# A change to a kernel

A Trainium2 kernel in raw Bass. Each change is traced through the code before it is run; then its result is given, and at the end why.

## The inputs

From the reference program:

~~~python
D_MODEL = 1024
BATCH = 1
SEQ = 512
DEPTH = 2
CHUNK = 64
N_MIXERS = 3
DEEPNORM_ALPHA = (2 * DEPTH) ** 0.25
DEEPNORM_BETA = (8 * DEPTH) ** -0.25
LN_EPS = 1e-5
RMS_EPS = 1e-6
NEG_INF = -1e30
GLA_HEADS = 4
GLA_DK = D_MODEL // 2 // GLA_HEADS
GLA_DV = D_MODEL // GLA_HEADS
GLA_GATE_RANK = 16
GLA_TAU = 16.0
GLA_HK = GLA_HEADS * GLA_DK
GLA_HV = GLA_HEADS * GLA_DV
RPA_HEADS = 16
RPA_HEAD_DIM = D_MODEL // RPA_HEADS
RPA_LEFT_CHUNKS = 8
RPA_BAND = (RPA_LEFT_CHUNKS + 1) * CHUNK
RPA_MAX_REL = 128
MLA_HEADS = 8
MLA_NOPE = 128
MLA_ROPE = 64
MLA_V = 128
MLA_Q_RANK = 384
MLA_KV_RANK = 256
MLA_QK = MLA_NOPE + MLA_ROPE
ROPE_BASE = 10000.0
Q_BLOCK = 128
FFN_HIDDEN = -(-8 * D_MODEL // (3 * 256)) * 256
N_GLA = len(range(0, DEPTH, N_MIXERS))
N_RPA = len(range(1, DEPTH, N_MIXERS))
N_MLA = len(range(2, DEPTH, N_MIXERS))
kernel_name = "hybrid_gla_chunkrel_mla_deepnorm"
_drawn_inputs = setup_inputs
def setup_inputs(seed: int = 0) -> dict:
    key = jax.random.key(seed)
    ks = jax.random.split(key, 20)
    D = D_MODEL
    gla_cols = 2 * GLA_HK + 2 * GLA_HV + GLA_GATE_RANK
    mla_cols = MLA_Q_RANK + MLA_KV_RANK + MLA_ROPE
    return {
        "x": jax.random.normal(ks[0], (BATCH, SEQ, D), jnp.float32),
        "gla_w_in": _w(ks[1], (N_GLA, D, gla_cols), D),
        "gla_w_gate_up": _w(ks[2], (N_GLA, GLA_GATE_RANK, GLA_HK), GLA_GATE_RANK),
        "gla_b_gate": 0.1 * jax.random.normal(ks[3], (N_GLA, GLA_HK), jnp.float32),
        "gla_norm_g": 1.0 + 0.02 * jax.random.normal(ks[4], (N_GLA, GLA_HV), jnp.float32),
        "gla_w_out": _w(ks[5], (N_GLA, GLA_HV, D), GLA_HV, DEEPNORM_BETA),
        "rpa_w_in": _w(ks[6], (N_RPA, D, 3 * D), D),
        "rpa_rel_bias": 0.5 * jax.random.normal(ks[7], (N_RPA, RPA_HEADS, 2 * RPA_MAX_REL + 1), jnp.float32),
        "rpa_w_out": _w(ks[8], (N_RPA, D, D), D, DEEPNORM_BETA),
        "mla_w_in": _w(ks[9], (N_MLA, D, mla_cols), D),
        "mla_q_norm_g": 1.0 + 0.02 * jax.random.normal(ks[10], (N_MLA, MLA_Q_RANK), jnp.float32),
        "mla_kv_norm_g": 1.0 + 0.02 * jax.random.normal(ks[11], (N_MLA, MLA_KV_RANK), jnp.float32),
        "mla_w_uq": _w(ks[12], (N_MLA, MLA_Q_RANK, MLA_HEADS * MLA_QK), MLA_Q_RANK),
        "mla_w_ukv": _w(ks[13], (N_MLA, MLA_KV_RANK, MLA_HEADS * (MLA_NOPE + MLA_V)), MLA_KV_RANK),
        "mla_w_out": _w(ks[14], (N_MLA, MLA_HEADS * MLA_V, D), MLA_HEADS * MLA_V, DEEPNORM_BETA),
        "ffn_w_in": _w(ks[15], (DEPTH, D, 2 * FFN_HIDDEN), D),
        "ffn_w_out": _w(ks[16], (DEPTH, FFN_HIDDEN, D), FFN_HIDDEN, DEEPNORM_BETA),
        "ln_g": 1.0 + 0.02 * jax.random.normal(ks[17], (DEPTH, 2, D), jnp.float32),
        "ln_b": 0.02 * jax.random.normal(ks[18], (DEPTH, 2, D), jnp.float32),
    }
def setup_inputs(seed=0):
    import zlib
    import numpy as np
    out = dict(_drawn_inputs(seed))
    spreads = {}
    factors = {'gla_b_gate': 6.384, 'gla_norm_g': 8.0, 'rpa_rel_bias': 2.886}
    for name, (base, spread) in spreads.items():
        noise = np.random.default_rng([zlib.crc32(name.encode()), seed]).standard_normal(out[name].shape)
        drawn = base * np.exp(spread * noise) if base else spread * noise
        out[name] = __import__('jax').numpy.asarray(drawn.astype(out[name].dtype))
    for name, factor in factors.items():
        out[name] = (out[name] * factor).astype(out[name].dtype)
    return out
~~~

## The kernel

This version passes the check below. Parts that the changes do not touch are left out, as marked.

~~~python
from contextlib import ExitStack
import numpy as np
import concourse.bass as bass
from concourse import mybir
F32 = mybir.dt.float32
F32R = mybir.dt.float32r
I32 = mybir.dt.int32
ALU = mybir.AluOpType
ACT = mybir.ActivationFunctionType
AX = mybir.AxisListType
P = 128
D_MODEL = 1024
SEQ = 512
# ... lines 14 to 20 left out
KD = D_MODEL // P
TILES = SEQ // P
HALF = 512
CHUNKS = SEQ // CHUNK
GLA_HEADS = 4
GLA_DK = D_MODEL // 2 // GLA_HEADS
GLA_DV = D_MODEL // GLA_HEADS
GLA_RANK = 16
LOW = 32
GLA_TAU = 16.0
GLA_HK = GLA_HEADS * GLA_DK
GLA_HV = GLA_HEADS * GLA_DV
# ... lines 33 to 39 left out
SLAB = 1024
RING = 4
# ... lines 42 to 56 stand in the diff
RPA_KQ = RPA_V + KD
# ... lines 58 to 71 left out
def place_of(n):
    for b in (FFN_IN[0], FFN_IN[1]):
        if b <= n < b + TAIL:
            return n - TAIL
        if b - TAIL <= n < b:
            return n + TAIL
    return n
# ... lines 79 to 91 left out
def raw_tables():
    slots, full, before, held, count = [], [], [], {}, [0] * (RAWS + MORE_RAWS)
    for pair in range(SLABS // 2):
        slot = pair % RAWS
        for f in range(DEPTH):
            q = pair - FFN_OUT[f] // 2
            if 0 <= q < DOWN // 2:
                slot = q % (RAWS + MORE_RAWS)
# ... lines 100 to 107 left out
def build_program(nc, a):
    ctx = ExitStack()
    with ctx:
        place = [(nc.sbuf_base + 31) // 32 * 32]
        def sb_at(name, shape, dt, offset):
            return nc.alloc_sbuf_tensor_at("s_" + name, shape, dt, offset=offset)
# ... lines 114 to 120 left out
        def sem(name):
            return ctx.enter_context(nc.semaphore(name))
        raw = sb("raw", [P, RAWS, 2, SLAB])
        w_hi = sb("w_hi", [P, RING, SLAB], F32R)
        s1_sum = sb_at("s1_sum", [P, RING, SLAB], F32, place[0])
        w_lo = sb("w_lo", [P, RING, SLAB], F32R)
        t_hi_at = place[0]
# ... lines 128 to 133 stand in the diff
        region = place[0]
        act_a = sb("act_a", [P, KF, SEQ])
        place[0] += 4 * KF * SEQ
        region_end = place[0]
        gate_at = place[0]
# ... lines 139 to 177 left out
        KB = 1024
# ... lines 179 to 188 left out
        def w_parts(n, cols):
            if n in w_early:
                return w_early[n][0][:, cols], w_early[n][1][:, cols]
            return w_hi[:, n % RING, cols], w_lo[:, n % RING, cols]
        SLOTS, FULL, HELD = raw_tables()
        more_raw = sb_at("more_raw", [P, MORE_RAWS, 2, SLAB], F32, t_lo_at)
        def raw_pair(slot):
            return raw[:, slot, :, :] if slot < RAWS else more_raw[:, slot - RAWS, :, :]
# ... lines 197 to 211 left out
        def halves_at(name, shape, hi, lo):
            return {"hi": sb_at(name + "_hi", shape, F32R, hi), "lo": sb_at(name + "_lo", shape, F32R, lo),
                    "sum": sb_at(name + "_sum", shape, F32, lo)}
# ... lines 215 to 221 left out
        EARLY_TOKS, LATE_TOKS = slice(0, SEQ // 2), slice(SEQ // 2, SEQ)
        get, at = carve(region, region_end)
        g_v = get("g_v", [P, TILES, D_MODEL])
        g_q = get("g_q", [P, GLA_HEADS, SEQ])
        g_ki = get("g_ki", [P, GLA_HEADS, SEQ])
        g_ke = get("g_ke", [P, GLA_HEADS, SEQ])
        rg_at = at[0]
        g_rg = get("g_rg", [P, TILES, D_MODEL])
# ... lines 230 to 234 left out
        g_am = get("g_am", [P, 2, GLA_HEADS * P])
# ... lines 236 to 241 stand in the diff
        g_e = get("g_e", [P, GLA_HEADS, SEQ])
        g_c = get("g_c", [P, GLA_HEADS, SEQ])
        get, _ = carve(kt_at, region_end)
        w_up = get("w_up", [GLA_RANK, GLA_HK])
        g_part = get("g_part", [P, SEQ])
        low_rows = get("low_rows", [P, SEQ], F32R)
        up_rows = get("up_rows", [P, GLA_HK], F32R)
        norm_g = sb_at("norm_g", [P, D_MODEL], F32, gate_at)
# ... lines 250 to 265 left out
        bank = [ctx.enter_context(nc.psum_tensor(f"bank{i}", [P, HALF], F32)) for i in range(8)]
        raw_full = [sem(f"raw_full{i}") for i in range(RAWS + MORE_RAWS)]
# ... lines 268 to 271 left out
        lo_done = sem("lo_done")
        slab_done = sem("slab_done")
# ... lines 274 to 277 left out
        h_full = sem("h_full")
# ... lines 279 to 308 left out
        copied = [sem(f"copied{n}") for n in range(2)]
# ... lines 310 to 337 stand in the diff
        ke_out = sem("ke_out")
# ... lines 339 to 381 left out
        GLA_Y_BANKS = [(4, 5), (2, 3), (4, 5), (0, 1)]
# ... lines 383 to 389 stand in the diff
        X_BLOCKS = [(slice(2, 3), slice(3, 4)), (slice(4, 6),), (slice(6, 8),)]
        SUM_BANKS = [{"a": (0, 1), "e": 4, "f": 5, "g": 3}, {"a": (6, 7), "e": 4, "f": 5, "g": 3}]
        DOWN_BANKS = [{"x": (6, 7), "y": (4, 5), "z": (0, 1), "w": (2, 3)}, {"x": (0, 1), "y": (4, 5), "z": (6, 7), "w": (2, 3)}]
        INTO = ("x", "z", "y", "x", "y", "x", "w")
        TAIL_FROM = JF - (2 * TAIL - 1)
        SOURCES = (("down", 0), ("down", 2), ("sums", 0), ("sums", 1), ("down", 3), ("sums", 2), ("sums", 3))
        SUM_STEPS = ((0, "down", 0), (0, "down", 1), (1, "sums", 0), (1, "down", 3),
                     (2, "down", 1), (2, "down", 3), (3, "sums", 1), (3, "down", 2))
        SUM_READY = {2: 2, 3: 4, 5: 6, 6: 8}
# ... lines 399 to 401 left out
        def blocks_of(n0, j):
            slot = (n0 + 2 * j) % RING
# ... lines 404 to 409 left out
        def parts_of(j):
            first, second = slice(0, SEQ // 2), slice(SEQ // 2, SEQ)
# ... lines 412 to 446 left out
        def _(sp):
            def load_pair(pair, slot):
                sp.dma_start(raw[:, slot, :, :], a["stream"][pair]).then_inc(raw_full[slot], 16)
            for i, (of_slab, j, cols) in enumerate(FIRST):
                if of_slab:
                    sp.dma_start(raw[:, 0, 0, cols], a["stream"][0][:, 0, cols]).then_inc(first_full[i], 16)
            sp.dma_start(raw[:, 0, 1, :], a["stream"][0][:, 1, :]).then_inc(raw_full[0], 16)
            sp.wait_ge(first_full[3], 16)
            load_pair(1, 1)
            sp.dma_start(wg_raw[:, :, :], a["w_gate_down"]).then_inc(small_full, 16)
            sp.dma_start(w_up[:, :], a["w_gate_up"]).then_inc(small_full, 16)
            sp.dma_start(b_gate[:, :], a["b_gate"]).then_inc(small_full, 16)
            for pair in range(RAWS, SLABS // 2):
                slot, n = SLOTS[pair], place_of(2 * pair)
                f = down_layer(n)
# ... lines 462 to 467 stand in the diff
                for p, j, blocks, at in down_runs(2 * (n - FFN_OUT[f])):
                    if slot >= RAWS:
                        sp.wait_ge(slab_done, FFN_OUT[f])
                    if p in SUM_READY:
                        sp.wait_ge(summed[f], 16 * SUM_READY[p])
                    array, which = SOURCES[p]
                    sp.dma_start(raw_pair(slot).rearrange("p a c -> p (a c)")[:, at * HALF:(at + blocks) * HALF],
                                 a[array][f, which, :, j * HALF:(j + blocks) * HALF]).then_inc(raw_full[slot], 16)
            for t in range(TILES - 1):
                sp.wait_ge(normed[3], t + 1)
                sp.dma_start(a["out"][t * P:(t + 1) * P, :], h[:, t, :]).then_inc(out_full, 16)
            for half in range(2):
                sp.wait_ge(normed[3], TILES + half)
                cols = slice(half * HALF, (half + 1) * HALF)
                sp.dma_start(a["out"][(TILES - 1) * P:, cols], h[:, TILES - 1, cols]).then_inc(out_full, 16)
            sp.wait_ge(out_full, 16 * (TILES + 1))
        @block.scalar
        def _(act):
            def split_hi(n):
                if n >= SLABS:
                    return
                pair = place_of(n) // 2
                act.wait_ge(raw_full[SLOTS[pair]], FULL[pair])
                before = n - 2 * RING if early_of(n - RING) is not None else n - RING
                if early_of(n) is not None:
                    if n < RPA_V:
                        act.wait_ge(inter_done, TILES - 1)
                    elif n < RPA_KQ:
                        act.wait_ge(op_lo[0], lo_parts_until(PRODUCTS - 1, 1))
                    else:
                        if early_of(n) == 0:
                            act.wait_ge(s_done, UNITS - PAIR_UNITS)
                        elif early_of(n) == 1:
                            act.wait_ge(s_done, UNITS)
                        elif early_of(n) == 2:
                            act.wait_ge(s_biased, UNITS)
                        else:
                            act.wait_ge(o_lo, RPA_PAIRS // 2)
                elif n >= RING:
                    act.wait_ge(slab_done, before + 1)
                cols, new = split_of(n)
                nc.scalar.activation(w_parts(n, cols)[0], raw_pair(SLOTS[pair])[:, n % 2, cols], ACT.Copy).then_inc(hi_done, new)
# ... lines 510 to 516 left out
            def load_gb(n):
                if n > 0:
                    act.wait_ge(normed[n - 1], TILES)
                act.dma_start(ln_gb[:, :, :], a["ln_gb"][n].partition_broadcast(P)).then_inc(gb_full, 16)
            def token_major(which, n0, bank_of, copy_out):
                for half in range(2):
                    for k in range(KD // 2):
                        n = n0 + half * (KD // 2) + k
                        split_hi(n + RING)
                    for t in range(TILES):
                        if t < TILES - 1:
                            act.wait_ge(tok_done[which], half * (TILES - 1) + t + 1)
                        else:
                            act.wait_ge(slab_done, n0 + (half + 1) * (KD // 2))
                        copy_out(half, t, bank[bank_of(half, t)]).then_inc(tok_out[which], 1)
# ... lines 532 to 709 left out
            for i in range(3):
                act.dma_start(x_t[:, 2 * i + 2:2 * i + 4, :], a["x_t"][:, 2 * i + 2:2 * i + 4, :]).then_inc(x_full[i], 16)
            for i, (of_slab, j, cols) in enumerate(FIRST):
                if of_slab:
                    act.wait_ge(first_full[i], 16)
                    nc.scalar.activation(w_hi[:, 0, cols], raw[:, 0, 0, cols], ACT.Copy).then_inc(first_hi, 1)
            act.wait_ge(first_hi, len(FIRST) // 2)
            for i in range(3):
# ... lines 718 to 720 left out
                for chunks in X_BLOCKS[i]:
                    nc.scalar.activation(t_hi[:, chunks, :], x_t[:, chunks, :], ACT.Copy).then_inc(x_hi, 1)
                if i > 0:
# ... lines 724 to 743 stand in the diff
            act.wait_ge(abs_done, GLA_HEADS)
# ... lines 745 to 773 stand in the diff
                    act.wait_ge(upd_done, t - 1)
                nc.scalar.activation(g_kt[:, t % 2, :], bank[5][:, :], ACT.Copy).then_inc(ke_out, 1)
# ... lines 776 to 967 left out
        def _(pool):
# ... lines 969 to 973 left out
            def split_lo(n):
                place = place_of(n)
                cols, new = split_of(n)
                hi, lo = w_parts(n, cols)
                pool.wait_ge(hi_done, place + 1)
                nc.gpsimd.tensor_tensor(lo, raw_pair(SLOTS[place // 2])[:, n % 2, cols], hi.bitcast(F32), ALU.subtract).then_inc(lo_done, new)
# ... lines 980 to 994 left out
            def block_sum(f, step):
                to, array, which = SUM_STEPS[step]
# ... lines 997 to 1002 left out
            def feed_forward(f, n0):
                def form_a22_low(i, j):
                    _, up_at, slot = blocks_of(n0, j)
# ... lines 1006 to 1025 left out
            nc.gpsimd.affine_select(out=causal[:, :, :], in_=causal[:, :, :], compare_op=ALU.is_ge, fill=0.0, base=0,
                                    pattern=[[0, GLA_HEADS], [1, P]], channel_multiplier=-1).then_inc(consts, 1)
# ... lines 1028 to 1050 stand in the diff
                nc.gpsimd.tensor_tensor(rstd_o[:, t, :], var_eps_o[:, t, :], minus_half[:, :], ALU.pow).then_inc(o_rstd, 1)
            for n in range(FFN_IN[0], FFN_IN[0] + TAIL):
                split_lo(n)
            out_projection(GLA_OUT, 0)
# ... lines 1055 to 1057 left out
            pool.wait_ge(lo_done, RPA_V + 1)
# ... lines 1059 to 1094 left out
        def _(dve):
# ... lines 1096 to 1100 left out
            def split_low(n):
                place = place_of(n)
                cols, new = split_of(n)
                hi, lo = w_parts(n, cols)
                dve.wait_ge(hi_done, place + 1)
                dve.wait_ge(lo_done, place)
                nc.vector.tensor_tensor(lo, raw_pair(SLOTS[place // 2])[:, n % 2, cols], hi.bitcast(F32), ALU.subtract).then_inc(lo_done, new)
# ... lines 1108 to 1355 left out
                    nc.vector.tensor_tensor(w_s32[j]["sum"][:, 0, :], raw[:, slot, 0, 0:HALF], raw[:, slot, 1, 0:HALF],
                                            ALU.subtract).then_inc(w_summed[f], 1)
# ... lines 1358 to 1362 left out
                    nc.vector.tensor_tensor(w_s32[j]["sum"][:, 1, :], s1_sum[:, up_at, 0:HALF], raw[:, slot, 0, 0:HALF],
                                            ALU.subtract).then_inc(w_summed[f], 1)
                    dve.wait_ge(w_summed[f], i * 8 + (4 * j + 3))
                    nc.vector.tensor_tensor(w_s4[j]["sum"][:, :], raw[:, slot, 0, HALF:], w_s32[j]["sum"][:, 1, :],
                                            ALU.subtract).then_inc(w_summed[f], 1)
# ... lines 1368 to 1375 left out
                    nc.vector.tensor_tensor(w_s32[j]["lo"][:, :, :], w_s32[j]["sum"][:, :, :], w_s32[j]["hi"][:, :, :].bitcast(F32),
                                            ALU.subtract).then_inc(form_lo[f], 1)
# ... lines 1378 to 1384 left out
                    nc.vector.tensor_tensor(w_s4[j]["lo"][:, :], w_s4[j]["sum"][:, :], w_s4[j]["hi"][:, :].bitcast(F32),
                                            ALU.subtract).then_inc(form_lo[f], 1)
# ... lines 1387 to 1439 left out
                    nc.vector.tensor_tensor(x_sums[name]["lo"][:, :, :], x_sums[name]["sum"][:, :, :],
                                            x_sums[name]["hi"][:, :, :].bitcast(F32), ALU.subtract).then_inc(x_sum_lo[f], 1)
# ... lines 1442 to 1479 left out
            def slab_low(n):
                dve.wait_ge(hi_done, n + 1)
                nc.vector.tensor_tensor(w_lo[:, n, :], raw[:, n // 2, n % 2, :], w_hi[:, n, :].bitcast(F32),
                                        ALU.subtract).then_inc(lo_done, 2 if n == 1 else 1)
            for i in range(3):
                if i == 0:
                    slab_low(1)
                for j, chunks in enumerate(X_BLOCKS[i]):
                    dve.wait_ge(x_hi, (i + 1 if i else j) + 1)
                    nc.vector.tensor_tensor(t_lo[:, chunks, :], x_t[:, chunks, :], t_hi[:, chunks, :].bitcast(F32),
                                            ALU.subtract).then_inc(x_lo, 1)
                if i > 0:
                    slab_low(i + 1)
# ... lines 1493 to 1514 stand in the diff
                    dve.wait_ge(x_lo, 4)
                    dve.wait_ge(first_by_dve, 6)
                nc.vector.tensor_scalar(g_c[:, hd, :], bank[hd][:, :], b_gate[:, hd:hd + 1], 0.0, ALU.add, ALU.min).then_inc(min_done, 1)
            dve.wait_ge(min_done, GLA_HEADS)
# ... lines 1519 to 1521 left out
            for hd in range(GLA_HEADS):
                nc.vector.tensor_tensor_scan(g_c[:, hd, :], keep[:, :], g_c[:, hd, :], 0.0, ALU.mult, ALU.add).then_inc(cum_done, 1)
            dve.wait_ge(cum_done, GLA_HEADS)
# ... lines 1525 to 1554 stand in the diff
                    dve.wait_ge(intra_done, t - 1)
# ... lines 1556 to 1746 left out
        def _(pe):
            def three(out, l_hi, l_lo, r_hi, r_lo, start, stop, skip=False):
                nc.tensor.matmul(out, l_hi, r_hi, start=start, stop=False, skip_group_check=skip)
                nc.tensor.matmul(out, l_hi, r_lo, start=False, stop=False, skip_group_check=skip)
                return nc.tensor.matmul(out, l_lo, r_hi, start=False, stop=stop, skip_group_check=skip)
# ... lines 1752 to 1867 left out
            def feed_forward(f, n0, ln):
# ... lines 1869 to 1891 left out
                def x_block(half, toks):
                    ks = slice(half * KD // 2, (half + 1) * KD // 2)
# ... lines 1894 to 1896 left out
                def pair(i, j, first):
# ... lines 1898 to 1925 left out
                    product(out_g, a22, x_block(0, LATE_TOKS), True).then_inc(multiplied[f], 1)
                    pe.wait_ge(form_lo[f], i * 8 + (4 * j + 4))
                    pe.wait_ge(copied[f], i * 6 + (3 * j + 3))
                    product(out_a, s4, x_block(1, LATE_TOKS), False).then_inc(slab_done, 2)
# ... lines 1930 to 1935 left out
            for _ in range(WARM):
# ... lines 1937 to 1971 stand in the diff
                    if hd == GLA_HEADS - 1:
                        last.then_inc(ke_turned, 1)
            def gla_scores(t, heads=range(GLA_HEADS)):
                toks = slice(t * P, (t + 1) * P)
                for hd in heads:
                    last = nc.tensor.matmul(bank[4][:, hd * P:(hd + 1) * P], g_ki[:, hd, toks], g_q[:, hd, toks],
                                            start=True, stop=True)
                    if hd == GLA_HEADS - 1:
                        last.then_inc(sc_done, 1)
# ... lines 1981 to 1998 left out
            def turn_y(t):
                pe.wait_ge(y_done, t + 1)
# ... lines 2001 to 2012 stand in the diff
                    if t >= 1:
# ... lines 2014 to 2018 left out
                    gla_scores(t + 1)
                else:
# ... lines 2021 to 2026 stand in the diff
                if t >= 1:
# ... lines 2028 to 2163 left out
            PIECES = {0: (0, 6), 2: (0, 3), 3: (0, 7)}
            FIRST_PIECES = {0: (0, 5), 2: (1, 4), 3: (0, 6)}
# ... lines 2166 to 2183 left out
            for r, (p, tiles) in enumerate(ROUNDS):
                for t in tiles:
                    scores(p, t)
                beside, behind = (FIRST_PIECES if p == 0 else PIECES)[tiles[0]]
# ... lines 2188 to 2234 left out
def _rows(w):
    return w.reshape(-1, P, SLAB)
def _token_major(w):
    return w.reshape(KD // 2, 2, P, 2, HALF).transpose(3, 0, 2, 1, 4).reshape(KD, P, SLAB)
def _paired(x, y):
    return np.stack([x, y], axis=1).reshape(-1, P, SLAB)
def kernel(x, gla_w_in, gla_w_gate_up, gla_b_gate, gla_norm_g, gla_w_out,
# ... lines 2242 to 2247 left out
    g_in = np.asarray(gla_w_in)[0]
    q_end, k_end = GLA_HK, 2 * GLA_HK
    v_end, r_end = k_end + GLA_HV, k_end + 2 * GLA_HV
    r_in = np.asarray(rpa_w_in)[0]
    ffn_in, ffn_out = np.asarray(ffn_w_in), np.asarray(ffn_w_out)
# ... lines 2253 to 2261 stand in the diff
        + ffn(1))
    assert stream.shape == (SLABS, P, SLAB)
    stream = stream[np.argsort([place_of(n) for n in range(SLABS)])]
    rel = np.asarray(rpa_rel_bias)[0]
    last = rel[:, 2 * RPA_MAX_REL:]
    arrays = {
# ... lines 2268 to 2273 stand in the diff
        "w_gate_up": np.ascontiguousarray(np.asarray(gla_w_gate_up)[0]),
        "b_gate": np.ascontiguousarray(np.asarray(gla_b_gate)[0].reshape(GLA_HEADS, P).T),
        "norm_g": np.ascontiguousarray(np.asarray(gla_norm_g)[0]),
        "rel_bias": np.ascontiguousarray(np.concatenate([rel, np.repeat(last, BIAS_ROW - rel.shape[1], axis=1)], axis=1)[:, ::-1]),
        "far_bias": np.ascontiguousarray(last[:, 0]),
        "ln_gb": np.ascontiguousarray(np.stack([np.asarray(ln_g), np.asarray(ln_b)], axis=2).reshape(2 * DEPTH, 2, D_MODEL)),
    }
    nc = bacc.Bacc("TRN2", target_bir_lowering=False, num_devices=1)
# ... lines 2282 to 2287 stand in the diff
    return r.results[0]["out"].reshape(1, SEQ, D_MODEL)
~~~

## The check

Each version is built for the chip and then run in the instruction-level simulator with its race detector on. The run must end, and the outputs must be finite and agree with the reference within bounds. A version can fail by a data race, a semaphore race, a deadlock, NaN or inf, wrong values, a read of memory that it has not written, or a refusal by the build. The simulator fills memory that was never written with NaN and refuses most reads of bytes that still belong to an earlier tile.

## Change 1, to the kernel above

~~~diff
--- before.py
+++ after.py
@@ -42,15 +42,16 @@
 RAWS = 2
 MORE_RAWS = 2
 GLA_V = 0
-GLA_R = GLA_V + KD
-GLA_QK = GLA_R + KD
-GLA_OUT = GLA_QK + 2 * GLA_HEADS
+GLA_QK = GLA_V + KD
+GLA_R = GLA_QK + 2 * GLA_HEADS
+GLA_OUT = GLA_R + 2 * 7
 FFN_IN = [GLA_OUT + KD, 0]
 JF = KF // 2
 PRODUCTS = 7
 BLOCKS = PRODUCTS * JF
 DOWN = -(-BLOCKS // 4) * 2
 SUM_BYTES = JF * HALF
+R_SUM_BYTES = KD // 2 * HALF
 LAST_SLAB = BLOCKS // 2
 FFN_OUT = [FFN_IN[0] + 2 * KF, 0]
 RPA_V = FFN_OUT[0] + DOWN
@@ -128,6 +129,7 @@
         t_hi = sb("t_hi", [P, KD, SEQ], F32R)
         t_lo_at = place[0]
         t_lo = sb("t_lo", [P, KD, SEQ], F32R)
+        h_at = place[0]
         h = sb("h", [P, TILES, D_MODEL])
         gb_at = place[0]
         ln_gb = sb("ln_gb", [P, 2, D_MODEL])
@@ -236,6 +238,9 @@
         get, _ = carve(rg_at, region_end)
         wg = get("wg", [P, KD, P], F32R)
         wg_raw = get("wg_raw", [P, KD, GLA_RANK])
+        qk_raw = sb_at("qk_raw", [P, 2, 2, SEQ], F32, rg_at)
+        r_ops = [halves_at(f"r_op{i}", [P, KD // 2, SEQ // 2], at_, at_ + 4 * KB)
+                 for i, at_ in enumerate((h_at, h_at + 8 * KB, gb_at))]
         get, _ = carve(on_at, region_end)
         x_t = get("x_t", [P, KD, SEQ])
         get, _ = carve(on_at, region_end)
@@ -310,28 +315,29 @@
         combined = [sem(f"combined{n}") for n in range(2)]
         gated = [sem(f"gated{n}") for n in range(2)]
         half_prod = [sem(f"half_prod{n}") for n in range(2)]
-        tok_done = [sem(f"tok_done{n}") for n in range(3)]
+        tok_done = {n: sem(f"tok_done{n}") for n in (0, 2)}
         tok_out = [sem(f"tok_out{n}") for n in range(3)]
-        wg_hi_done = sem("wg_hi_done")
-        wg_lo_done = sem("wg_lo_done")
-        up_hi_done = sem("up_hi_done")
-        up_lo_done = sem("up_lo_done")
+        rows_hi = sem("rows_hi")
+        rows_lo = sem("rows_lo")
         low_done = sem("low_done")
         low_part = sem("low_part")
         low_sum = sem("low_sum")
-        low_hi_done = sem("low_hi_done")
-        low_lo_done = sem("low_lo_done")
         up_done = sem("up_done")
         abs_done = sem("abs_done")
         min_done = sem("min_done")
         log_done = sem("log_done")
         cum_done = sem("cum_done")
-        centred_cum = sem("centred_cum")
-        ends_done = sem("ends_done")
-        rest_done = sem("rest_done")
+        gate_steps = sem("gate_steps")
         exps_done = sem("exps_done")
         rg_done = sem("rg_done")
+        qk_copied = sem("qk_copied")
         qk_scaled = sem("qk_scaled")
+        r_blocks = sem("r_blocks")
+        r_op_sum = sem("r_op_sum")
+        r_op_hi = sem("r_op_hi")
+        r_op_lo = sem("r_op_lo")
+        r_copied = sem("r_copied")
+        r_merged = sem("r_merged")
         zeroed = sem("zeroed")
         am_zeroed = sem("am_zeroed")
         ke_turned = sem("ke_turned")
@@ -383,7 +389,9 @@
         GLA_O_BANKS = [(2, 3), (0, 1), (2, 3), (0, 1)]
         GLA_U_BANKS = (6, 7)
         MIDDLE = P // 2 - 1
-        EARLY_R = 3
+        EARLY_QK = 3
+        R_BANKS = {"x": (0, 1), "y": (4, 5), "z": (6, 7), "w": (2, 3)}
+        R_QUARTERS = ((0, 0), (1, 0), (0, 1), (1, 1), (2, 1), (3, 1), (2, 0), (3, 0))
         KE_TOKENS = SEQ - P
         FIRST = [(True, 0, slice(0, HALF)), (False, 0, slice(0, SEQ)),
                  (True, 1, slice(HALF, SLAB)), (False, 1, slice(0, SEQ))]
@@ -462,6 +470,13 @@
                 if HELD[pair] is not None:
                     sp.wait_ge(hi_done, 2 * HELD[pair] + 2)
                     sp.wait_ge(lo_done, 2 * HELD[pair] + 2)
+                if GLA_R <= n < GLA_OUT:
+                    p = (n - GLA_R) // 2
+                    if p in SUM_READY:
+                        sp.wait_ge(r_blocks, 16 * SUM_READY[p])
+                    array, which = SOURCES[p]
+                    sp.dma_start(raw_pair(slot).rearrange("p a c -> p (a c)"), a["r_" + array][which]).then_inc(raw_full[slot], 16)
+                    continue
                 if f is None:
                     sp.dma_start(raw_pair(slot), a["stream"][pair]).then_inc(raw_full[slot], 16)
                     continue
@@ -724,20 +739,21 @@
                     split_hi(i + 1)
             act.wait_ge(small_full, 48)
             act.wait_ge(zeroed, 3)
-            nc.scalar.activation(wg[:, :, 0:GLA_RANK], wg_raw[:, :, :], ACT.Copy).then_inc(wg_hi_done, 1)
+            nc.scalar.activation(wg[:, :, 0:GLA_RANK], wg_raw[:, :, :], ACT.Copy).then_inc(rows_hi, 1)
             for group in (0, 2):
-                nc.scalar.activation(up_rows[group * LOW:group * LOW + GLA_RANK, :], w_up[:, :], ACT.Copy).then_inc(up_hi_done, 1)
+                nc.scalar.activation(up_rows[group * LOW:group * LOW + GLA_RANK, :], w_up[:, :], ACT.Copy).then_inc(rows_hi, 1)
             token_major(0, GLA_V, lambda half, t: 4 * half + t, lambda half, t, b: nc.scalar.activation(
                 g_v[:, t, half * HALF:(half + 1) * HALF], b[:, :], ACT.Copy))
             act.dma_start(norm_g[:, :], a["norm_g"].partition_broadcast(P)).then_inc(norm_full, 16)
-            act.dma_start(h[:, :, :], a["x"].rearrange("(t p) d -> p t d", p=P)).then_inc(h_full, 16)
-            load_gb(0)
+            for i in range(3):
+                act.wait_ge(r_op_sum, i + 1)
+                nc.scalar.activation(r_ops[i]["hi"][:, :, :], r_ops[i]["sum"][:, :, :], ACT.Copy).then_inc(r_op_hi, 1)
             act.wait_ge(low_done, 1)
             nc.scalar.activation(g_part[LOW:LOW + GLA_RANK, :], bank[0][0:GLA_RANK, :], ACT.Copy).then_inc(low_part, 1)
             act.wait_ge(low_sum, 1)
             for group in (0, 1):
                 nc.scalar.activation(low_rows[group * LOW:group * LOW + GLA_RANK, :], g_part[0:GLA_RANK, :],
-                                     ACT.Copy).then_inc(low_hi_done, 1)
+                                     ACT.Copy).then_inc(rows_hi, 1)
             for hd in range(GLA_HEADS):
                 act.wait_ge(up_done, hd + 1)
                 nc.scalar.activation(g_e[:, hd, :], bank[hd][:, :], ACT.Abs, bias=b_gate[:, hd:hd + 1]).then_inc(abs_done, 1)
@@ -745,29 +761,71 @@
             nc.scalar.activation(g_e[:, :, :], g_e[:, :, :], ACT.Exp, scale=-1.0).then_inc(act_step, 1)
             act.wait_ge(act_step, 1)
             nc.scalar.activation(g_e[:, :, :], g_e[:, :, :], ACT.Ln, bias=1.0).then_inc(log_done, 1)
-            for n in range(GLA_R, GLA_R + EARLY_R):
+            def copy_qk(hd, is_k):
+                act.wait_ge(slab_done, GLA_QK + 2 * hd + is_k + 1)
+                nc.scalar.activation(qk_raw[:, hd, is_k, :], bank[4 + 2 * hd + is_k][:, :], ACT.Copy).then_inc(qk_copied, 1)
+            for n in range(GLA_QK, GLA_QK + EARLY_QK):
                 split_hi(n + RING)
-            act.wait_ge(centred_cum, 1)
+            for hd in range(2):
+                for is_k in range(2):
+                    copy_qk(hd, is_k)
+            split_hi(GLA_QK + EARLY_QK + RING)
+            act.wait_ge(gate_steps, 1)
             nc.scalar.activation(g_q[:, :, :], g_e[:, :, :], ACT.Exp, scale=1.0 / GLA_TAU).then_inc(exps_done, 1)
             nc.scalar.activation(g_ki[:, :, :], g_e[:, :, :], ACT.Exp, scale=-1.0 / GLA_TAU).then_inc(exps_done, 1)
-            act.wait_ge(ends_done, 1)
+            act.wait_ge(gate_steps, 2)
             nc.scalar.activation(decay[:, :, :], ends[:, :, :], ACT.Exp, scale=1.0 / GLA_TAU).then_inc(exps_done, 1)
-            act.wait_ge(rest_done, 1)
+            act.wait_ge(gate_steps, 3)
             nc.scalar.activation(g_ke[:, :, 0:KE_TOKENS], g_c[:, :, 0:KE_TOKENS], ACT.Exp, scale=1.0 / GLA_TAU).then_inc(exps_done, 1)
-            for half in range(2):
-                for k in range(KD // 2):
-                    n = GLA_R + half * (KD // 2) + k
-                    if n >= GLA_R + EARLY_R:
-                        split_hi(n + RING)
-                for t in range(TILES):
-                    if t < TILES - 1:
-                        act.wait_ge(tok_done[1], half * (TILES - 1) + t + 1)
-                    else:
-                        act.wait_ge(slab_done, GLA_R + (half + 1) * (KD // 2))
-                    nc.scalar.activation(g_rg[:, t, half * HALF:(half + 1) * HALF],
-                                         bank[4 - 4 * half + t][:, :], ACT.Silu).then_inc(tok_out[1], 1)
-            for n in range(GLA_QK, GLA_OUT - 1):
-                split_hi(n + RING)
+            def r_split(first, end):
+                for slab in range(first, end):
+                    split_hi(GLA_R + slab)
+            def r_done(p):
+                act.wait_ge(slab_done, GLA_R + 2 * p + 2)
+            def r_copy(b, quarter):
+                t, half = R_QUARTERS[quarter]
+                nc.scalar.activation(g_rg[:, t, half * HALF:(half + 1) * HALF], bank[R_BANKS[b][t % 2]][:, :],
+                                     ACT.Copy).then_inc(r_copied, 1)
+            def r_silu(quarter):
+                t, half = R_QUARTERS[quarter]
+                act.wait_ge(r_merged, quarter + 1)
+                nc.scalar.activation(g_rg[:, t, half * HALF:(half + 1) * HALF], g_rg[:, t, half * HALF:(half + 1) * HALF],
+                                     ACT.Silu).then_inc(tok_out[1], 1)
+            r_split(0, 5)
+            r_done(0)
+            act.wait_ge(qk_scaled, 6)
+            r_copy("x", 0)
+            r_copy("x", 1)
+            r_split(5, 8)
+            r_silu(0)
+            r_silu(1)
+            r_split(8, 9)
+            r_done(2)
+            act.wait_ge(r_op_sum, 4)
+            nc.scalar.activation(r_ops[0]["hi"][:, :, :], g_rg[:, 2:4, 0:HALF].rearrange("p t (k c) -> p t k c", k=2),
+                                 ACT.Copy).then_inc(r_op_hi, 1)
+            r_copy("y", 4)
+            r_copy("y", 5)
+            r_split(9, 11)
+            r_done(3)
+            r_copy("x", 2)
+            r_copy("x", 3)
+            r_split(11, 14)
+            for n in range(GLA_OUT, GLA_OUT + 2):
+                split_hi(n)
+            r_silu(2)
+            r_silu(3)
+            r_done(5)
+            act.dma_start(h[:, :, :], a["x"].rearrange("(t p) d -> p t d", p=P)).then_inc(h_full, 16)
+            load_gb(0)
+            act.wait_ge(r_op_lo, 4)
+            r_copy("x", 6)
+            r_copy("x", 7)
+            r_silu(4)
+            r_silu(5)
+            split_hi(GLA_OUT + 2)
+            r_silu(6)
+            r_silu(7)
             def ke_tile_out(t):
                 act.wait_ge(ke_turned, t + 1)
                 if t >= 2:
@@ -1028,23 +1086,27 @@
             pool.wait_ge(consts, 6)
             nc.gpsimd.memset(keep[:, :].rearrange("p (t i) -> p t i", i=P)[:, :, 0:1], 0.0).then_inc(consts, 1)
             pool.wait_ge(lo_done, RING)
+            def r_block_sum(step):
+                to, array, which = SUM_STEPS[step]
+                if step:
+                    pool.wait_ge(r_blocks, 16 * step)
+                if step % 2:
+                    nc.gpsimd.dma_start(a["r_sums"][to], a["r_" + array][which], accum_op=ALU.add,
+                                        max_dma_last_dim=R_SUM_BYTES).then_inc(r_blocks, 16)
+                else:
+                    nc.gpsimd.dma_start(a["r_sums"][to], a["r_" + array][which], max_dma_last_dim=R_SUM_BYTES).then_inc(r_blocks, 16)
             for n in range(GLA_V, GLA_R):
                 split_lo(n + RING)
+                if n % 2 == 1:
+                    r_block_sum(n // 2)
             pool.wait_ge(norm_full, 16)
-            for k in range(KD // 2):
-                split_lo(GLA_R + k + RING)
-            for half in range(2):
-                for t in range(TILES):
-                    if half == 0 and t == 2:
-                        split_lo(GLA_R + KD // 2 + RING)
-                    cols = slice(half * HALF, (half + 1) * HALF)
-                    pool.wait_ge(tok_out[1], half * TILES + t + 1)
-                    nc.gpsimd.tensor_tensor(g_rg[:, t, cols], g_rg[:, t, cols], norm_g[:, cols], ALU.mult).then_inc(rg_done, 1)
-                if half == 0:
-                    for k in range(1, KD // 2):
-                        split_lo(GLA_R + KD // 2 + k + RING)
-            for n in range(GLA_QK, GLA_OUT):
-                split_lo(n + RING)
+            pool.wait_ge(lo_done, GLA_OUT)
+            for quarter, (t, half) in enumerate(R_QUARTERS):
+                cols = slice(half * HALF, (half + 1) * HALF)
+                pool.wait_ge(tok_out[1], quarter + 1)
+                nc.gpsimd.tensor_tensor(g_rg[:, t, cols], g_rg[:, t, cols], norm_g[:, cols], ALU.mult).then_inc(rg_done, 1)
+                if quarter % 2 == 1:
+                    split_lo(GLA_OUT + quarter // 2)
             for t in range(TILES):
                 pool.wait_ge(o_stats, t + 1)
                 own(nc.gpsimd.tensor_scalar(var_eps_o[:, t, :], mv_o[:, t, :, 1], LN_EPS, None, ALU.add))
@@ -1493,22 +1555,42 @@
             nc.vector.memset(wg[:, :, :].bitcast(F32), 0.0).then_inc(zeroed, 1)
             nc.vector.memset(low_rows[:, :].bitcast(F32), 0.0).then_inc(zeroed, 1)
             nc.vector.memset(up_rows[:, :].bitcast(F32), 0.0).then_inc(zeroed, 1)
-            dve.wait_ge(wg_hi_done, 1)
+            dve.wait_ge(rows_hi, 1)
             dve.wait_ge(zeroed, 3)
             nc.vector.tensor_tensor(wg[:, :, LOW:LOW + GLA_RANK], wg_raw[:, :, :], wg[:, :, 0:GLA_RANK].bitcast(F32),
-                                    ALU.subtract).then_inc(wg_lo_done, 1)
-            dve.wait_ge(up_hi_done, 2)
+                                    ALU.subtract).then_inc(rows_lo, 1)
+            dve.wait_ge(rows_hi, 3)
             for group in (1, 3):
                 nc.vector.tensor_tensor(up_rows[group * LOW:group * LOW + GLA_RANK, :], w_up[:, :],
-                                        up_rows[0:GLA_RANK, :].bitcast(F32), ALU.subtract).then_inc(up_lo_done, 1)
+                                        up_rows[0:GLA_RANK, :].bitcast(F32), ALU.subtract).then_inc(rows_lo, 1)
+            def x_half(second_k, toks):
+                return x_t[:, second_k * (KD // 2):(second_k + 1) * (KD // 2), toks]
+            r1, r2, r4 = (r_ops[i]["sum"][:, :, :] for i in range(3))
+            nc.vector.tensor_tensor(r1, x_half(0, LATE_TOKS), x_half(1, LATE_TOKS), ALU.subtract).then_inc(r_op_sum, 1)
+            dve.wait_ge(r_op_sum, 1)
+            nc.vector.tensor_tensor(r2, r1, x_half(0, EARLY_TOKS), ALU.subtract).then_inc(r_op_sum, 1)
+            dve.wait_ge(r_op_sum, 2)
+            nc.vector.tensor_tensor(r4, r2, x_half(1, EARLY_TOKS), ALU.add).then_inc(r_op_sum, 1)
+            for t in range(2):
+                ks = slice(2 * t, 2 * t + 2)
+                last = nc.vector.tensor_tensor(g_rg[:, 2 + t, 0:HALF].rearrange("p (k c) -> p k c", k=2), x_t[:, ks, EARLY_TOKS],
+                                               x_t[:, ks, LATE_TOKS], ALU.subtract)
+            last.then_inc(r_op_sum, 1)
+            dve.wait_ge(r_op_sum, 4)
+            def r_op_low(i, src):
+                nc.vector.tensor_tensor(r_ops[i]["lo"][:, :, :], src, r_ops[i]["hi"][:, :, :].bitcast(F32),
+                                        ALU.subtract).then_inc(r_op_lo, 1)
+            for i in range(3):
+                dve.wait_ge(r_op_hi, i + 1)
+                r_op_low(i, r_ops[i]["sum"][:, :, :])
             dve.wait_ge(low_part, 1)
             nc.vector.tensor_tensor(g_part[0:GLA_RANK, :], bank[0][LOW:LOW + GLA_RANK, :], g_part[LOW:LOW + GLA_RANK, :],
                                     ALU.add).then_inc(low_sum, 1)
             dve.wait_ge(low_sum, 1)
-            dve.wait_ge(low_hi_done, 2)
+            dve.wait_ge(rows_hi, 5)
             for group in (2, 3):
                 nc.vector.tensor_tensor(low_rows[group * LOW:group * LOW + GLA_RANK, :], g_part[0:GLA_RANK, :],
-                                        low_rows[0:GLA_RANK, :].bitcast(F32), ALU.subtract).then_inc(low_lo_done, 1)
+                                        low_rows[0:GLA_RANK, :].bitcast(F32), ALU.subtract).then_inc(rows_lo, 1)
             for hd in range(GLA_HEADS):
                 dve.wait_ge(abs_done, hd + 1)
                 if hd == 0:
@@ -1525,30 +1607,63 @@
             cum = g_c[:, :, :].rearrange("p h (t i) -> p (h t) i", i=P)
             nc.vector.tensor_tensor(g_e[:, :, :].rearrange("p h (t i) -> p (h t) i", i=P), cum,
                                     cum[:, :, MIDDLE:MIDDLE + 1].to_broadcast([P, GLA_HEADS * TILES, P]),
-                                    ALU.subtract).then_inc(centred_cum, 1)
-            dve.wait_ge(centred_cum, 1)
+                                    ALU.subtract).then_inc(gate_steps, 1)
+            dve.wait_ge(gate_steps, 1)
             nc.vector.tensor_tensor(ends[:, :, :], g_e[:, :, :].rearrange("p h (t i) -> p h t i", i=P)[:, :, 0:TILES - 1, P - 1],
                                     g_c[:, :, :].rearrange("p h (t i) -> p h t i", i=P)[:, :, 1:TILES, MIDDLE],
-                                    ALU.add).then_inc(ends_done, 1)
-            dve.wait_ge(ends_done, 1)
+                                    ALU.add).then_inc(gate_steps, 1)
+            dve.wait_ge(gate_steps, 2)
             for hd in range(GLA_HEADS):
                 last = nc.vector.tensor_tensor(g_c[:, hd, 0:KE_TOKENS].rearrange("p (t i) -> p t i", i=P),
                                                ends[:, hd, :].unsqueeze(2).to_broadcast([P, TILES - 1, P]),
                                                g_e[:, hd, 0:KE_TOKENS].rearrange("p (t i) -> p t i", i=P), ALU.subtract)
-            last.then_inc(rest_done, 1)
+            last.then_inc(gate_steps, 1)
             dve.wait_ge(exps_done, 4)
+            def qk_of(hd, is_k):
+                return qk_raw[:, hd, is_k, :] if hd < 2 else bank[4 + 2 * (hd % 2) + is_k][:, :]
             def scale_q(hd):
-                nc.vector.scalar_tensor_tensor(out=g_q[:, hd, :], in0=bank[4 + 2 * (hd % 2)][:, :], scalar=GLA_DK ** -0.5,
+                nc.vector.scalar_tensor_tensor(out=g_q[:, hd, :], in0=qk_of(hd, 0), scalar=GLA_DK ** -0.5,
                                                in1=g_q[:, hd, :], op0=ALU.mult, op1=ALU.mult).then_inc(qk_scaled, 1)
             def scale_k(hd):
-                b_k = bank[5 + 2 * (hd % 2)]
-                nc.vector.tensor_tensor(g_ke[:, hd, 0:KE_TOKENS], b_k[:, 0:KE_TOKENS], g_ke[:, hd, 0:KE_TOKENS],
+                nc.vector.tensor_tensor(g_ke[:, hd, 0:KE_TOKENS], qk_of(hd, 1)[:, 0:KE_TOKENS], g_ke[:, hd, 0:KE_TOKENS],
                                         ALU.mult).then_inc(qk_scaled, 1)
-                nc.vector.tensor_tensor(g_ki[:, hd, :], b_k[:, :], g_ki[:, hd, :], ALU.mult).then_inc(qk_scaled, 1)
+                nc.vector.tensor_tensor(g_ki[:, hd, :], qk_of(hd, 1), g_ki[:, hd, :], ALU.mult).then_inc(qk_scaled, 1)
             for hd in range(GLA_HEADS):
-                for i, scale_part in enumerate((scale_k, scale_q) if hd == GLA_HEADS - 1 else (scale_q, scale_k)):
-                    dve.wait_ge(slab_done, GLA_QK + 2 * hd + i + 1)
+                for i, scale_part in enumerate((scale_q, scale_k)):
+                    if hd < 2:
+                        dve.wait_ge(qk_copied, 2 * hd + i + 1)
+                    else:
+                        dve.wait_ge(slab_done, GLA_QK + 2 * hd + i + 1)
                     scale_part(hd)
+            def r_low(first, end):
+                for slab in range(first, end):
+                    split_low(GLA_R + slab)
+            def r_add(quarter, first, second, op):
+                t, half = R_QUARTERS[quarter]
+                out = g_rg[:, t, half * HALF:(half + 1) * HALF]
+                first, second = (out if b is None else bank[R_BANKS[b][t % 2]][:, :] for b in (first, second))
+                nc.vector.tensor_tensor(out, first, second, op).then_inc(r_merged, 1)
+            dve.wait_ge(lo_done, GLA_R + RING)
+            r_low(4, 7)
+            dve.wait_ge(slab_done, GLA_R + 4)
+            dve.wait_ge(r_copied, 2)
+            r_add(0, None, "z", ALU.add)
+            r_add(1, None, "z", ALU.add)
+            r_low(7, 10)
+            dve.wait_ge(r_op_hi, 4)
+            r_op_low(0, g_rg[:, 2:4, 0:HALF].rearrange("p t (k c) -> p t k c", k=2))
+            r_low(10, 14)
+            dve.wait_ge(slab_done, GLA_R + 10)
+            dve.wait_ge(r_copied, 6)
+            r_add(2, "y", None, ALU.subtract)
+            r_add(3, "y", None, ALU.subtract)
+            dve.wait_ge(slab_done, GLA_R + 12)
+            r_add(4, None, "x", ALU.subtract)
+            r_add(5, None, "x", ALU.subtract)
+            dve.wait_ge(slab_done, GLA_R + 14)
+            dve.wait_ge(r_copied, 8)
+            r_add(6, None, "w", ALU.add)
+            r_add(7, None, "w", ALU.add)
             def mask_scores(t):
                 dve.wait_ge(sc_done, t + 1)
                 if t >= 2:
@@ -1937,35 +2052,59 @@
                 nc.tensor.matmul(bank[7][:, 0:2 * P], g_am[:, 0, 0:P], g_am[:, 0, P:3 * P], start=True, stop=True)
             nc.tensor.matmul(bank[7][:, 0:P], g_am[:, 0, 0:P], g_am[:, 0, P:2 * P], start=True, stop=True)
             token_major(0, GLA_V, lambda half, t: 4 * half + t)
-            pe.wait_ge(wg_lo_done, 1)
+            pe.wait_ge(rows_lo, 1)
             pe.wait_ge(tok_out[0], 1)
             for k in range(KD):
                 nc.tensor.matmul(bank[0][:, :], wg[:, k, :], t_hi[:, k, :], start=(k == 0), stop=False)
                 last = nc.tensor.matmul(bank[0][:, :], wg[:, k, :], t_lo[:, k, :], start=False, stop=(k == KD - 1))
             last.then_inc(low_done, 1)
             def gate_up():
-                pe.wait_ge(up_lo_done, 2)
-                pe.wait_ge(low_lo_done, 2)
+                pe.wait_ge(rows_lo, 3)
+                pe.wait_ge(rows_lo, 5)
                 pe.wait_ge(tok_out[0], TILES)
                 for hd in range(GLA_HEADS):
                     nc.tensor.matmul(bank[hd][:, :], up_rows[:, hd * GLA_DK:(hd + 1) * GLA_DK], low_rows[:, :],
                                      start=True, stop=True).then_inc(up_done, 1)
-            def r_free(half, t):
-                if half == 0:
-                    pe.wait_ge(tok_out[0], TILES + t + 1)
-                else:
-                    pe.wait_ge(abs_done, t + 1)
-                    pe.wait_ge(min_done, t + 1)
-            token_major(1, GLA_R, lambda half, t: 4 - 4 * half + t, r_free, beside=gate_up)
             for hd in range(GLA_HEADS):
-                for is_k in ((1, 0) if hd == GLA_HEADS - 1 else (0, 1)):
-                    n = GLA_QK + 2 * hd + (1 - is_k if hd == GLA_HEADS - 1 else is_k)
+                for is_k in range(2):
+                    n = GLA_QK + 2 * hd + is_k
                     pe.wait_ge(lo_done, place_of(n) + 1)
                     if hd < 2:
-                        pe.wait_ge(tok_out[1], 2 * hd + is_k + 1)
+                        pe.wait_ge(tok_out[0], TILES + 2 * hd + is_k + 1)
                     else:
-                        pe.wait_ge(qk_scaled, 3 * (hd - 2) + 1 + 2 * is_k)
+                        pe.wait_ge(qk_copied, 2 * (hd - 2) + is_k + 1)
                     columns_piece(n, 4 + 2 * (hd % 2) + is_k, range(KD)).then_inc(slab_done, 1)
+                    if n == GLA_QK:
+                        gate_up()
+            def r_operand(p):
+                if p in (0, 1, PRODUCTS - 1):
+                    ks = slice(0, KD // 2) if p == 0 else slice(KD // 2, KD)
+                    toks = LATE_TOKS if p == PRODUCTS - 1 else EARLY_TOKS
+                    return t_hi[:, ks, toks], t_lo[:, ks, toks]
+                op = r_ops[(p - 2) % 3]
+                return op["hi"][:, :, :], op["lo"][:, :, :]
+            for p in range(PRODUCTS):
+                if p == 0:
+                    pe.wait_ge(abs_done, GLA_HEADS)
+                    pe.wait_ge(min_done, GLA_HEADS)
+                if p == 1:
+                    pe.wait_ge(qk_scaled, 3 * GLA_HEADS)
+                if 2 <= p <= 5:
+                    pe.wait_ge(r_op_lo, p - 1)
+                if 3 <= p <= 5:
+                    pe.wait_ge(r_copied, 2 * (p - 2))
+                op_hi_, op_lo_ = r_operand(p)
+                for j in range(KD // 2):
+                    n = GLA_R + 2 * p + j // 2
+                    if j % 2 == 0:
+                        pe.wait_ge(lo_done, place_of(n) + 1)
+                    for i in range(2):
+                        toks = slice(i * P, (i + 1) * P)
+                        last = three(bank[R_BANKS[INTO[p]][i]][:, :], op_hi_[:, j, toks], op_lo_[:, j, toks],
+                                     *w_parts(n, slice(j % 2 * HALF, (j % 2 + 1) * HALF)),
+                                     INTO[p] not in INTO[:p] and j == 0, j == KD // 2 - 1, True)
+                    if j % 2:
+                        last.then_inc(slab_done, 1)
             def turn_ke(t, heads=range(GLA_HEADS)):
                 for hd in heads:
                     last = nc.tensor.transpose(bank[5][:, hd * P:(hd + 1) * P], g_ke[:, hd, t * P:(t + 1) * P], ident[:, :])
@@ -2001,12 +2140,9 @@
                 turn(GLA_YT, t, g_on, GLA_Y_BANKS)
             pe.wait_ge(consts, 7)
             pe.wait_ge(tok_out[0], 2 * TILES)
-            pe.wait_ge(qk_scaled, 3 * GLA_HEADS - 1)
+            pe.wait_ge(r_merged, 4)
             turn_ke(0)
-            gla_scores(0, range(GLA_HEADS - 1))
-            pe.wait_ge(qk_scaled, 3 * GLA_HEADS)
-            gla_scores(0, (GLA_HEADS - 1,))
-            pe.wait_ge(tok_out[1], 2 * TILES)
+            gla_scores(0)
             for t in range(TILES):
                 if t + 1 < TILES:
                     pe.wait_ge(ke_out, t + 1)
@@ -2021,6 +2157,8 @@
                     pe.wait_ge(sc_masked, TILES)
                     turn_y(0)
                 pe.wait_ge(sc_masked, t + 1)
+                if t == 0:
+                    pe.wait_ge(r_merged, 2 * TILES)
                 if t >= 2:
                     pe.wait_ge(o_raw, 2 * (t - 1))
                 intra(t)
@@ -2253,9 +2391,8 @@
     def ffn(i):
         return [_paired(_columns(ffn_in[i][:, :FFN]), _columns(ffn_in[i][:, FFN:])), np.zeros((DOWN, P, SLAB), np.float32)]
     g_qk = _paired(_columns(g_in[:, :q_end]), _columns(g_in[:, q_end:k_end]))
-    g_qk = np.concatenate([g_qk[:-2], g_qk[:-3:-1]])
     stream = np.concatenate(
-        [_token_major(g_in[:, k_end:v_end]), _token_major(g_in[:, v_end:r_end]), g_qk, _rows(np.asarray(gla_w_out)[0])]
+        [_token_major(g_in[:, k_end:v_end]), g_qk, np.zeros((GLA_OUT - GLA_R, P, SLAB), np.float32), _rows(np.asarray(gla_w_out)[0])]
         + ffn(0)
         + [_token_major(r_in[:, 2 * D_MODEL:]),
            _paired(_columns(r_in[:, D_MODEL:2 * D_MODEL]), _columns(r_in[:, :D_MODEL])), _rows(np.asarray(rpa_w_out)[0])]
@@ -2268,6 +2405,8 @@
         "stream": np.ascontiguousarray(stream.reshape(SLABS // 2, 2, P, SLAB).transpose(0, 2, 1, 3)),
         "down": np.ascontiguousarray(np.stack([
             w.reshape(JF, 2, P, 2, HALF).transpose(1, 3, 2, 0, 4).reshape(4, P, JF * HALF) for w in ffn_out])),
+        "r_down": np.ascontiguousarray(
+            g_in[:, v_end:r_end].reshape(2, KD // 2, P, 2, HALF).transpose(0, 3, 2, 1, 4).reshape(4, P, KD // 2 * HALF)),
         "x": np.ascontiguousarray(x2),
         "x_t": np.ascontiguousarray(x2.T.reshape(KD, P, SEQ).transpose(1, 0, 2)),
         "w_gate_down": np.ascontiguousarray(g_in[:, r_end:].reshape(KD, P, GLA_RANK).transpose(1, 0, 2)),
@@ -2282,6 +2421,7 @@
     aps = {n: nc.dram_tensor(n, v.shape, mybir.dt.from_np(v.dtype), kind="ExternalInput").ap() for n, v in arrays.items()}
     aps["bias_rows"] = nc.dram_tensor("bias_rows", (RPA_HEADS, P, BIAS_ROW), F32, kind="Internal").ap()
     aps["sums"] = nc.dram_tensor("sums", (DEPTH, 4, P, JF * HALF), F32, kind="Internal").ap()
+    aps["r_sums"] = nc.dram_tensor("r_sums", (4, P, KD // 2 * HALF), F32, kind="Internal").ap()
     aps["out"] = nc.dram_tensor("out", (SEQ, D_MODEL), F32, kind="ExternalOutput").ap()
     build_program(nc, aps)
     r = run_bass_kernel_spmd(nc, [arrays], core_ids=[0])
~~~

### Trace

1. Hunks in order.
   - Constants: `GLA_QK`=8, `GLA_R`=16 (14 slabs), `GLA_OUT`=30, `FFN_IN[0]`=38 (was 32).
   - Buffers: `qk_raw` (8 KiB at `rg_at`) and `r_ops` over `h` and `ln_gb`.
   - Semaphores: merged `rows_hi`, `rows_lo`, `gate_steps`; new `r_*`.
   - Tables: `R_BANKS`, `R_QUARTERS`.
   - sp: loads for the R pairs.
   - ACT: operand highs, QK copies, R copies and Silu.
   - Pool: block sums, new split order.
   - DVE: operand sums and lows, merges.
   - PE: QK before R, seven products.
   - Host: stream order, `r_down`, `r_sums`.

2. Do the merged semaphores keep one writer each? `rows_hi` is ACT only: wg 1, up 2 and 3, low 4 and 5. `rows_lo` is DVE only, in the same pattern. The waits at 1, 3 and 5 match. `gate_steps` is DVE only, 1, 2, 3. No different increments can meet one wait.

3. Algebra. Tokens x K give A11..A22; `r_down` gives B11, B12, B21, B22. `SUM_STEPS` give s0=B11+B12, s1=s0+B22, s2=B12+B22, s3=s1+B21. With D=A21-A22: p0=A11·B11, p1=A12·B21, p2=D·s0, p3=(D-A11)·s1, p4=(D-A11+A12)·B22, p5=(A11-A21)·s2, p6=A22·s3.
   - Quarters 0,1: p0+p1 = C11.
   - Quarters 2,3: y-out = p2+p4-p0-p3 = A11·B12+A12·B22.
   - Quarters 4,5: p2-(p0+p3+p5) = A21·B12+A22·B22.
   - Quarters 6,7: p0+p3+p5+p6 = A21·B11+A22·B21.

   All four are right. `start` is true only for the first product into each bank set at j=0, so p3, p4 and p5 accumulate onto set bits.

4. Weights: `transpose(0, 3, 2, 1, 4)` puts j in 512-column blocks, two per slab. PE reads `n = GLA_R + 2 * p + j // 2`, columns `j % 2`. These match. Pool sums wait `16 * step` before each step, so sp's waits at 32, 64, 96 and 128 are met only by completed steps.

5. Aliases.
   - `r_ops[i]` is 8 KiB, hi 4 and lo 4. Two fill `h`'s 16 KiB and one fills `ln_gb`'s 8 KiB. Their loads follow `r_done(5)`, slab_done 28, when p2 to p5 have ended.
   - Rewriting `r_ops[0]` follows `r_done(2)`; the lo half follows `r_op_hi` 4.
   - `qk_raw` covers t=0,1 of `g_rg`; `act.wait_ge(qk_scaled, 6)` precedes `r_copy("x", 0)`. It also covers wg, whose last reader signals `low_done`, already awaited by ACT.
   - The p5 operand stash sits in t=2,3, columns 0:512. Quarters 4,5 use the other columns, and quarters 6,7 wait `r_op_lo` 4.
   - `x_t` may share bytes with `g_e` and `g_c`. ACT's Abs follows `low_sum`, which DVE issues after `dve.wait_ge(r_op_sum, 4)`. That orders it.

6. Shapes: `r_ops[0]["hi"][:, :, :]` is [128,4,256] and its source is [128,2,2,256]. Element counts agree and there are three free dims at most. The printed lines do not show whether the builder wants equal shapes. This stays a modest risk.

7. Deadlock, slabs by number.
   - ACT splits 12 to 15. Slab 16 needs slab_done 13, and PE reaches 12 after `qk_copied` 1.
   - Slab 20 needs slab_done 17, the first slab of p0, which needs `abs_done`, `min_done` and lo_done 17; Pool splits through 19.
   - DVE then takes 20 to 22 before merging. ACT supplies hi 20 to 23 before `r_silu(0)`.
   - Slab 24's raw pair 12 needs lo of 20,21, done. Slab 26 needs lo of 22,23, done.
   - Slab 28 needs lo of 24,25, hi supplied by `r_split(9, 11)` and earlier.
   - Slab 30 needs lo 28 and slab_done 27. p5 has `r_op_lo` 4 and `r_copied` 6 by then.
   - `r_silu(2)` needs `r_merged` 3, after DVE lows 26 to 29, whose highs precede it.
   - Pool waits lo_done 30, then takes 30 to 33. No cycle appears.

8. Bank reuse on PE. Gate banks 0-3 wait tok_out 4; QK banks 4-7 wait tok_out 5 to 8. p0 waits `abs_done` and `min_done`. p1 waits `qk_scaled` 12, clearing 4-7. p3, p4 and p5 wait `r_copied` 2, 4, 6. `turn_ke(0)` and scores in banks 5,4 follow `r_merged` 4, and intra(0) in 2,3 follows `r_merged` 8. Write against read is covered.

9. Read against read in PSUM. The Trainium skill's PSUM page says a ScalarE read and a VectorE read of one bank and quadrant at once raise a collision, reads against reads included. Do ACT and DVE ever share a bank here?
   - Gate: DVE waits `abs_done`, hd+1 before reading `bank[hd]`, although it needs no value from Abs. Ordered.
   - r_add(0,1) read banks 6,7 while ACT has 0,1. r_add(2,3) read 4,5 after `r_copied` 6. Clean.
   - r_add(4): `dve.wait_ge(slab_done, GLA_R + 12)` then reads `bank[0]`; r_add(5) reads `bank[1]`. ACT: `r_done(5)` is the same slab_done 28, then `act.wait_ge(r_op_lo, 4)`, then `r_copy("x", 6)` reads `bank[0]`, `r_copy("x", 7)` `bank[1]`.

   DVE's `dve.wait_ge(r_copied, 8)` comes only after r_add(5). `r_merged` 5 is awaited by ACT only at `r_silu(4)`, after both copies. `r_op_lo` 4 was signalled long before. So nothing orders the two reads, on the same 128 partitions and the same bank.

10. Could other traffic order them? ACT runs `r_silu(2)` and `r_silu(3)` and two DMA issues first, which only shifts time. If p5 ends late, both engines are released by the same increment. No semaphore edge exists.

11. Layout shift: `FFN_IN[0]` goes from 0 to 2 modulo RING. `blocks_of` uses `(n0 + 2 * j) % RING`, but its raw-slot line is left out. Raw slot order at pair 41 follows computed `SLOTS` and `HELD`. Nothing visible breaks.

12. Weighing: values, aliases, semaphore counts and progress come out clean. The one visible fault is the unordered ACT and DVE read of banks 0 and 1 at the end of p5, a PSUM bank conflict. Whether the detector treats two reads as a conflict is the open point; the gate code's ordering of two such reads leans towards yes. Lesser risks are the shape mismatch and the unseen FFN slot line. The forecast is a bank conflict, with a pass nearly as likely.

Verdict before the run: it fails with a data race (chance of passing: 48 in 100).

### Result

The version failed with a data race.

~~~text
PsumBankConflict: PSUM bank conflict (core 0): Activation READ(bank0) and the earlier DVE READ(bank0) both use PSUM bank 0, partitions 0-31, and nothing orders them: the earlier instruction is DVE instruction #76 and engine Activation is only synchronized with DVE instructions through #75.
Prior Instruction I-3076 : DVE TensorTensor wait:S[slab_done]>=28 out=[dt.float32@s_g_rg_146_set+2560:[[4096, 128], [1, 512]]] in=[dt.float32@s_g_rg_146_set+2560:[[4096, 128], [1, 512]], dt.float32@bank0_set:[[512, 128], [1, 512]]] op=AluOpType.subtract  update:S[r_merged]++1
Current Instruction I-825 : ACT Activation wait:S[r_op_lo]>=4 out=[dt.float32@s_g_rg_146_set+2048:[[4096, 128], [1, 512]]] in=[dt.float32@bank0_set:[[512, 128], [1, 512]], 0, 1, 0] func=ActivationFunctionType.Copy  update:S[r_copied]++1
~~~

## Trying a fix

Step 9 found it. DVE #76 (waiting `slab_done` >= 28) is `r_add(4, None, "x", ALU.subtract)`; Activation (waiting `r_op_lo` >= 4, synchronized through #75) is `r_copy("x", 6)`. Both read bank 0; `r_add(5, ...)` and `r_copy("x", 7)` repeat the fault in bank 1. ACT needs `r_merged` 6 first.

~~~diff
--- before.py
+++ after.py
@@ -820,4 +820,5 @@
             load_gb(0)
             act.wait_ge(r_op_lo, 4)
+            act.wait_ge(r_merged, 6)
             r_copy("x", 6)
             r_copy("x", 7)
~~~

The wait puts both DVE reads of banks 0 and 1 before both ACT reads. No cycle follows: `r_merged` 6 needs `slab_done` 28, `r_copied` 6 and lows whose highs ACT has already supplied, while DVE awaits `r_copied` 8 only afterwards. No other printed R read has this overlap. The remaining risk is a fault the stop hid, most likely around the shifted FFN layout or left-out slot lines. A pass is likelier than not. Chance of passing: 82 in 100.

The patched version passed the check.

The pass confirms that the missing edge was the fault and that no second one lay behind it in the simulator; the patched version was not run on a chip. The patch cures it, at the price of one overlap: `r_copy("x", 6)` also waits for `r_add(5, ...)`, though `r_merged` 5 would do for its bank. By the code, awaiting `r_copied` 8 on DVE before `r_add(4, ...)` would serve too.

## Why change 1 failed

The PSUM page of the Trainium skill gives the rule: two engines may not use one bank and quadrant at once, two reads included. A shared matmul count orders each read after the matmul, not after the other read. Before the change ACT alone read the R products out of their banks, through Silu, so no such pair arose. On a chip, overlapping reads raise `PSUM_COLLISION` and mostly return wrong data; whether these overlap in time was not measured.

The trace in hindsight. The forecast of the trace was right, and steps 9 and 10 decided it. The result settles the open point of step 12: the detector does treat two reads as a bank conflict. The patched version's pass also settles the shape doubt of step 6 for the builder and simulator, and shows the slot shift of step 11 to be harmless there. Step 11 rests partly on left-out lines, though its "pair 41" follows from `FFN_OUT[0]` = 38 + 2 * 22 = 82, with `KF` = 22 taken from the reference's `FFN_HIDDEN` of 2816. The raw-slot waits of step 7 rest partly on `raw_tables`, also left out in part.

To carry over. When two engines use one PSUM bank and quadrant, two reads of a finished bank included, look for an order between the two accesses themselves, by one semaphore edge or a chain of them; a wait of both on the same matmul count gives none. A wait that an engine meets only after its own read does not put that read after the other engine's.
